# A change to a kernel

A Trainium2 kernel in Tile for eight cores. Each change is traced through the code before it is run; then its result is given, and at the end why.

## The inputs

From the reference program:

~~~python
D_MODEL = 1024
BATCH = 1
SEQ = 256
DEPTH = 2
CHUNK = 64
HEAD_DIM = 64
BLOCK_Q = 128
EPS = 1e-6
A_HEADS = 8
A_KV_HEADS = 2
WINDOW = 128
WINDOW_CHUNKS = WINDOW // CHUNK
B_HEADS = 8
C_HEADS = 8
N_BRANCHES = 3
A_Q = A_HEADS * HEAD_DIM
A_KV = A_KV_HEADS * HEAD_DIM
B_W = B_HEADS * HEAD_DIM
C_W = C_HEADS * HEAD_DIM
IN_SIZES = (A_Q, A_KV, A_KV, B_W, B_W, B_W, B_HEADS, C_W, C_W, C_W, N_BRANCHES * D_MODEL)
IN_COLS = sum(IN_SIZES)
FORGET_OFF = A_Q + 2 * A_KV + 3 * B_W
PEER_HEADS = 8
PEER_NKEYS = 128
PEER_EXPERTS = PEER_NKEYS * PEER_NKEYS
PEER_DKEY = 128
PEER_TOPK = 16
PEER_BLOCK = 128
ADA_PARTS = 6
kernel_name = "chunk_causal_hybrid_gated_mixers_peer"
_drawn_inputs = setup_float32
def setup_float32(seed: int = 0) -> dict:
    key = jax.random.key(0)
    ks = jax.random.split(key, 24)
    f32 = jnp.float32
    D, L = D_MODEL, DEPTH
    def nrm(k, shape, scale):
        return jax.random.normal(k, shape, f32) * scale
    col_scale = jnp.ones((IN_COLS,), f32).at[FORGET_OFF:FORGET_OFF + B_HEADS].set(0.1)
    return {
        'x': nrm(ks[0], (BATCH, SEQ, D), 1.0),
        'c': nrm(ks[1], (BATCH, D), 1.0),
        'w_ada': nrm(ks[2], (L, D, ADA_PARTS * D), 0.5 * D ** -0.5),
        'b_ada': nrm(ks[3], (L, ADA_PARTS * D), 0.02),
        'norm1_g': 1.0 + nrm(ks[4], (L, D), 0.02),
        'w_in': nrm(ks[5], (L, D, IN_COLS), D ** -0.5) * col_scale,
        'b_gate': nrm(ks[6], (L, N_BRANCHES, D), 0.02),
        'q_norm_a': 1.0 + nrm(ks[7], (L, HEAD_DIM), 0.02),
        'k_norm_a': 1.0 + nrm(ks[8], (L, HEAD_DIM), 0.02),
        'sinks': nrm(ks[9], (L, A_HEADS), 0.5),
        'q_norm_b': 1.0 + nrm(ks[10], (L, HEAD_DIM), 0.02),
        'k_norm_b': 1.0 + nrm(ks[11], (L, HEAD_DIM), 0.02),
        'b_forget': 2.0 + 4.0 * jax.random.uniform(ks[12], (L, B_HEADS), f32),
        'w_out_a': nrm(ks[13], (L, A_Q, D), A_Q ** -0.5),
        'w_out_b': nrm(ks[14], (L, B_W, D), B_W ** -0.5),
        'w_out_c': nrm(ks[15], (L, C_W, D), C_W ** -0.5),
        'w_out': nrm(ks[16], (L, D, D), D ** -0.5),
        'norm2_g': 1.0 + nrm(ks[17], (L, D), 0.02),
        'w_query': nrm(ks[18], (L, D, PEER_HEADS * PEER_DKEY), D ** -0.5),
        'q_norm_peer': 1.0 + nrm(ks[19], (L, PEER_DKEY), 0.02),
        'sub_keys_1': nrm(ks[20], (L, PEER_HEADS, PEER_NKEYS, PEER_DKEY // 2), (PEER_DKEY // 2) ** -0.5),
        'sub_keys_2': nrm(ks[21], (L, PEER_HEADS, PEER_NKEYS, PEER_DKEY // 2), (PEER_DKEY // 2) ** -0.5),
        'expert_u': nrm(ks[22], (L, PEER_EXPERTS, D), D ** -0.5),
        'expert_v': nrm(ks[23], (L, PEER_EXPERTS, D), 0.5),
    }
def setup_float32(seed=0):
    import zlib
    import numpy as np
    out = dict(_drawn_inputs(seed))
    spreads = {}
    factors = {'norm1_g': 5.408,
     'b_gate': 8.0,
     'q_norm_a': 8.0,
     'k_norm_a': 8.0,
     'sinks': 7.264,
     'q_norm_b': 8.0,
     'k_norm_b': 8.0,
     'norm2_g': 3.197,
     'q_norm_peer': 3.22}
    for name, (base, spread) in spreads.items():
        noise = np.random.default_rng([zlib.crc32(name.encode()), seed]).standard_normal(out[name].shape)
        drawn = base * np.exp(spread * noise) if base else spread * noise
        out[name] = jnp.asarray(drawn.astype(out[name].dtype))
    for name, factor in factors.items():
        out[name] = (out[name] * factor).astype(out[name].dtype)
    return out
def setup_inputs():
    return {k: jnp.asarray(v).astype(jnp.bfloat16) for k, v in setup_float32(0).items()}
~~~

## The kernel

This version passes the check below. Parts that the changes do not touch are left out, as marked.

~~~python
import numpy as np
import ml_dtypes
from concourse import mybir
import concourse.bass as bass
F32 = mybir.dt.float32
BF = mybir.dt.bfloat16
F16 = mybir.dt.float16
U32 = mybir.dt.uint32
AF = mybir.ActivationFunctionType
OP = mybir.AluOpType
AX = mybir.AxisListType
GROUPS = [list(range(8))]
EPS = 1e-6
D = 1024
# ... lines 15 to 26 left out
def _constants():
# ... lines 28 to 49 left out
    iota8 = np.repeat(np.arange(128, dtype=np.float32), 8)[None, :].repeat(128, 0)
# ... lines 51 to 57 left out
    c32 = np.concatenate([ident, triT, -np.ones((128, 128), np.float32)], 1)
    return pack, ab.astype(bf), c32, ident.astype(np.float16), iota8.astype(np.float16), np.concatenate([idx7, pos], 1).astype(np.uint32)
def kernel(tc, ins, outs):
    nc = tc.nc
    out = outs[0]
    V, S, P = nc.vector, nc.scalar, nc.tensor
    pack_np, ab_np, c32_np, id16_np, iota8_np, ints_np = _constants()
    d_pack = nc.inline_tensor(pack_np, name="cpack")
    d_ab = nc.inline_tensor(ab_np, name="cab")
    d_iota8 = nc.inline_tensor(iota8_np, name="ciota")
    d_c32 = nc.inline_tensor(c32_np, name="cc32")
    d_id16 = nc.inline_tensor(id16_np, name="cid16")
    d_ints = nc.inline_tensor(ints_np, name="cints")
    pid = nc.sync.partition_id()
    def ds(a, n):
        return bass.ds(a, n)
    import contextlib
    es = contextlib.ExitStack()
    with es:
        cst = es.enter_context(tc.sbuf_pool(name="cst", bufs=1))
        wts = es.enter_context(tc.sbuf_pool(name="wts", bufs=1))
        sb = es.enter_context(tc.sbuf_pool(name="sb", bufs=1))
# ... lines 80 to 87 stand in the diff
            kw = {} if bufs is None else {"bufs": bufs}
            return (pool or sb).tile(list(shape), dt, name=tag, tag=t, **kw)
        def pg(shape, dt=F32):
            return ps.tile(list(shape), dt, name="pg", tag="pg", bufs=4)
        def pu(shape, dt=F32):
            return ps.tile(list(shape), dt, name="pu", tag="pu", bufs=2)
        def pv(shape, dt=F32):
            return ps.tile(list(shape), dt, name="pv", tag="pv", bufs=2)
        def mm(o, l, r, start, stop, skip=False):
            P.matmul(o, lhsT=l, rhs=r, start=start, stop=stop, skip_group_check=skip)
        ET = mybir.EngineType
        es.enter_context(tc.manual_schedule(engines={ET.PE, ET.Activation, ET.DVE, ET.SP}))
        def xch(dst, src, **kw):
            with tc.collective(replica_groups=GROUPS, shared_outs=[dst], sems=1) as cc:
                (recv,) = cc.sems
                inc = cc.remote_dma_broadcast_einops(dst, src, remote_sem=recv, **kw)
                cc.wait_inc(recv, inc, acquire=[dst])
        W = [dict(), dict()]
        def load_c(l):
            w = wts.tile([128, 8, 128], BF, name="w_c", tag="w_c")
            src = ins["w_in"][l].rearrange("(k p) c -> p k c", p=128)
            nc.sync.dma_start(out=w[:, :, 0:64], in_=src[:, :, ds(pid * 64 + OFF_QC, 64)])
            nc.sync.dma_start(out=w[:, :, 64:128], in_=src[:, :, ds(pid * 64 + OFF_KC, 64)])
            return w
        def load_nat(l):
            w = wts.tile([128, 8, 449], BF, name="w_nat", tag="w_nat")
            src = ins["w_in"][l].rearrange("(k p) c -> p k c", p=128)
            kvh = nc.sync.snap(pid // 4)
            for c0, off in ((0, pid * 64 + OFF_QA), (64, kvh * 64 + OFF_KA), (128, pid * 64 + OFF_QB), (192, pid * 64 + OFF_KB),
                            (257, kvh * 64 + OFF_VA), (321, pid * 64 + OFF_VB), (385, pid * 64 + OFF_VC)):
                nc.sync.dma_start(out=w[:, :, c0:c0 + 64], in_=src[:, :, ds(off, 64)])
            nc.sync.dma_start(out=w[:, :, 256:257], in_=src[:, :, ds(pid + OFF_FB, 1)], allow_slow_non_contiguous=True)
            return w
        def load_gate(l):
            w = wts.tile([128, 8, 384], BF, name="w_gate", tag="w_gate")
            src = ins["w_in"][l].rearrange("(k p) c -> p k c", p=128)
            for b in range(3):
                nc.sync.dma_start(out=w[:, :, b * 128:(b + 1) * 128], in_=src[:, :, ds(pid * 128 + OFF_GL + b * 1024, 128)])
            return w
        def load_abc(l):
            w = wts.tile([64, 3, 8, 128], BF, name="w_abc", tag="w_abc")
            for b, n in enumerate(("w_out_a", "w_out_b", "w_out_c")):
                nc.sync.dma_start(out=w[:, b], in_=ins[n][l].rearrange("(h p) c -> p h c", p=64)[:, :, ds(pid * 128, 128)])
            return w
        def load_wo(l):
            w = wts.tile([128, 1024], BF, name="w_o", tag="w_o")
            nc.sync.dma_start(out=w[:], in_=ins["w_out"][l][ds(pid * 128, 128), :])
            return w
        def load_wq(l):
            w = wts.tile([128, 8, 128], BF, name="w_q", tag="w_q")
            nc.sync.dma_start(out=w[:], in_=ins["w_query"][l].rearrange("(k p) c -> p k c", p=128)[:, :, ds(pid * 128, 128)])
            kk = wts.tile([128, 2, 64], BF, name="kk", tag="kk")
# ... lines 140 to 153 stand in the diff
        def load_ada(i):
            l, base, per, off = ada_spec[i]
            t = wts.tile([128, 8, 256], BF, name="ada", tag="ada", bufs=2)
            nc.sync.dma_start(out=t[:], in_=wada[l].rearrange("(k p) c -> p k c", p=128)[:, :, ds(pid * per + base + off, 256)])
# ... lines 158 to 169 stand in the diff
        triT = cp[:, 512:640]
        cmask = cp[:, 640:1024]
        bmask = cp[:, 1024:1408]
        i16 = cp[:, 1408:1424]
        nones = cp[:, 1424:1552]
        id32, tri32, no32 = c32[:, 0:128], c32[:, 128:256], c32[:, 256:384]
# ... lines 176 to 194 stand in the diff
        nc.sync.dma_start(out=vr[54:60, :], in_=ins["b_ada"][1][ds(pid * 768, 768)].rearrange("(a b) -> a b", b=128))
        snk = tl([128, 2, 2], BF, "snk", cst)
# ... lines 197 to 215 stand in the diff
        V.memset(ones_1[:], 1.0)
        eps_t = tl([128, 1], F32, "eps_t", cst)
        V.memset(eps_t[:], EPS)
        one_t = tl([128, 1], F32, "one_t", cst)
        V.memset(one_t[:], 1.0)
        bds = [tl([128, 256], BF, "bd%d" % l) for l in range(2)]
        for l in range(2):
            V.memset(bds[l][:], 0.0)
# ... lines 224 to 229 stand in the diff
        def fill(n=1):
            for _ in range(n):
                flush()
                if fillers:
                    fillers.pop(0)()
        def add_u_fillers(l, uT, idx):
            for i in idx:
                for a in range(4):
                    def f(i=i, a=a):
                        u = W[l]["u"][i]
                        pt = pu([128, 8, 128], BF)
                        for k in range(8):
                            P.transpose(pt[:, k], u[:, a, k * 128:(k + 1) * 128], ident)
# ... lines 243 to 249 stand in the diff
        e_c = tl([128, 8], F32, "e_c")
        S.activation(e_c[:], c_sb[:], AF.Exp, scale=-1.0)
        V.tensor_scalar(e_c[:], e_c[:], 1.0, None, OP.add)
        V.reciprocal(e_c[:], e_c[:])
# ... lines 254 to 259 stand in the diff
        V.tensor_copy(vt0[:], vt_p[:, 0:18])
        def matvec(i, bias, dst):
            w = adas[i]
            p = pv([128, 2, 2])
            for j in range(2):
                for k in range(8):
                    mm(p[:, j], w[:, k, j * 128:(j + 1) * 128], sil[:, k], k == 0, k == 7)
            V.tensor_tensor(dst, p[:, :, 0], bias, OP.add)
            V.tensor_tensor(dst, p[:, :, 1], dst, OP.add)
        modA_s = tl([128, 2], F32, "modA_s", cst)
        matvec(0, vt0[:, 0:2], modA_s[:])
        modA = tl([128, 8, 2], F32, "modA", cst)
# ... lines 272 to 293 stand in the diff
        mods[0]["a1"], mods[0]["sh1"] = a1[:], mA[:, 0:8]
        hT0 = tl([128, 8, 256], F16, "hTm")
        hT0lo = tl([128, 8, 256], F16, "hTlo")
        for kt in range(8):
            h32 = tl([128, 256], F32, "h32", bufs=2)
            S.activation(h32[:], pts[kt // 2][:, kt % 2, :], AF.Identity, scale=mods[0]["a1"][:, kt:kt + 1], bias=mods[0]["sh1"][:, kt:kt + 1])
            V.tensor_copy(hT0[:, kt, :], h32[:])
            V.tensor_tensor(hT0lo[:, kt, :], h32[:], hT0[:, kt, :], OP.subtract)
        vt = tl([128, 60], F32, "vt", cst)
        n2g = vt[:, 18:34].rearrange("p (l k) -> p l k", l=2)
        nbg = tl([128, 6], F32, "nbg", cst)
# ... lines 305 to 343 left out
        def norm_own(a, sh):
            sq = tl([128, 8, 32], BF, "sq")
# ... lines 346 to 351 left out
            rs = tl([128, 32], F32, "rs")
# ... lines 353 to 356 left out
            V.tensor_tensor(ho[:], xa[:], bc_t(sh), OP.add)
            return ho
        def gather_h(ho):
            hT = tl([128, 8, 8, 32], F16, "hT")
            xch(hT[:].rearrange("p r k t -> p r (k t)"), ho[:].rearrange("p k t -> p (k t)"), repeat="R p f -> S p R f")
            return hT
        def keys(l):
            pk = pg([128, 128], BF)
            P.transpose(pk[:], W[l]["kk"][:].rearrange("p a d -> p (a d)"), ident)
            V.tensor_copy(bds[l][0:64, 0:128], pk[0:64, :])
            V.tensor_copy(bds[l][64:128, 128:256], pk[64:128, :])
        def mixers(l, hr, extra):
# ... lines 369 to 423 stand in the diff
            for b in range(2):
                S.copy(vv[:, b], nat[b][:, 257:449])
            fa = tl([128, 2], F32, "fa")
            S.activation(fa[:], fx[:], AF.Abs)
            S.activation(fa[:], fa[:], AF.Exp, scale=-1.0)
            S.activation(fa[:], fa[:], AF.Ln, bias=one_t[:])
            fill()
            qkT = tl([64, 4, 256], HT, "qkT")
            pqs = {}
            for i2 in (1, 0):
                pq = pg([64, 2, 256], HT)
# ... lines 435 to 443 left out
            S.activation(aT[:], pz[:], AF.Exp)
            nx = tl([128, 2], F32, "nx")
            V.tensor_scalar(nx[:], fx[:], -1.0, 0.0, OP.mult, OP.max)
            V.tensor_tensor(nx[:], nx[:], fa[:], OP.add)
            hi = tl([128, 2], F16, "lfhi")
            V.tensor_copy(hi[:], nx[:])
            lo = tl([128, 2], F16, "lflo")
            V.tensor_tensor(lo[:], nx[:], hi[:], OP.subtract)
            for i2 in (1, 0):
                V.tensor_scalar(qkT[:, 2 * i2], pqs[i2][:, 0], gqk[:, l, 2 * i2:2 * i2 + 1], None, OP.mult)
                S.activation(qkT[:, 2 * i2 + 1], pqs[i2][:, 1], AF.Copy, scale=gqk[:, l, 2 * i2 + 1:2 * i2 + 2])
                if i2 == 1:
# ... lines 456 to 461 stand in the diff
                py = pg([64, 256])
                mm(py[:], vv[:, 0, b * 64:(b + 1) * 64], aT_[:, 0:256], True, False)
# ... lines 464 to 469 stand in the diff
                pS = pg([128, 384])
                if b == 0:
                    mm(pS[:], ident, ab[:], True, False, True)
                else:
                    mm(pS[:], ident, bmask, True, False, True)
                    for i in range(2):
                        mm(pS[:], lf[:, 2 * i], tri3, False, False, True)
                        mm(pS[:, 256:384], lf[:, 2 * i + 1], tri3[:, 0:128], False, False, True)
# ... lines 478 to 484 stand in the diff
                nm = tl([128, 2], F32, "nm%d" % b)
                V.tensor_reduce(nm[:, 0:1], pSs[b][:, 0:128], AX.X, OP.max, negate=True)
                V.tensor_reduce(nm[:, 1:2], pSs[b][:, 128:384], AX.X, OP.max, negate=True)
                if b == 0:
                    V.tensor_scalar(nm[:], nm[:], nsn[:, l, 0:1], None, OP.min)
                pe = tl([128, 384], F16, "pe%d" % b)
                den = tl([128, 2], F32, "den%d" % b)
                S.activation(pe[:, 0:128], pSs[b][:, 0:128], AF.Exp, bias=nm[:, 0:1], accum_out=den[:, 0:1])
                S.activation(pe[:, 128:384], pSs[b][:, 128:384], AF.Exp, bias=nm[:, 1:2], accum_out=den[:, 1:2])
                if b == 0:
# ... lines 495 to 500 stand in the diff
                    V.tensor_tensor(den[:], den[:], es_[:], OP.add)
                V.reciprocal(den[:], den[:])
                V.tensor_scalar(pe[:, 0:128], pe[:, 0:128], den[:, 0:1], None, OP.mult)
                V.tensor_scalar(pe[:, 128:384], pe[:, 128:384], den[:, 1:2], None, OP.mult)
# ... lines 505 to 525 stand in the diff
            for n, b in enumerate((2, 1, 0)):
                p = pg([128, 256])
                for r in range(8):
                    mm(p[:], w["abc"][:, b, r], yd[b][:, r], r == 0, r == 7)
                V.tensor_tensor(acc[:] if n == 0 else tmp[:], p[:], gt[:, b], OP.mult)
# ... lines 531 to 537 stand in the diff
                p = pg([128, 2, 256])
                for i in range(2):
                    dt = 2 * d2 + i
                    mm(p[:, i], w["wo"][:, dt * 128:(dt + 1) * 128], mg[:], True, True)
                src = p[:].rearrange("p i (s t) -> p s i t", t=32)
                dst = wos[:, :, 2 * d2:2 * d2 + 2, :]
# ... lines 544 to 550 stand in the diff
                mm(po[:].rearrange("p k t -> p (k t)"), ident, wod[:, r], r == 0, r == 7)
            return po
        def resid(po, g):
            t = tl([128, 8, 32], F32, "rt")
            V.tensor_tensor(t[:], po[:], bc_t(g), OP.mult)
            V.tensor_tensor(xT[:], xT[:], t[:], OP.add)
        def peer(l, hT, uT, mid, fin):
            w = W[l]
            bd = bds[l]
            hk = lambda k: hT[:, :, k, :]
            act = [tl([128, 8, 8, 32], F16, "act%d" % i) for i in range(2)]
            up = []
            def u_mm(j2):
                p = pu([128, 2, 256])
                for j in range(2):
                    e0 = (2 * j2 + j) * 128
                    for k in range(8):
                        mm(p[:, j], uT[:, k, e0:e0 + 128], hk(k), k == 0, k == 7)
                up.append(p)
# ... lines 570 to 577 left out
            sq = tl([128, 256], F32, "sqq")
# ... lines 579 to 585 left out
            rq = tl([128, 2], F32, "rq")
# ... lines 587 to 589 left out
            for j2 in range(1, 6):
                u_mm(j2)
                u_act(j2 - 1)
            sc = tl([128, 4, 128], F32, "sc")
            V.scalar_tensor_tensor(sc[:].rearrange("p a n -> p (a n)").bitcast(U32), psc[:].rearrange("p b n -> p (b n)").bitcast(U32),
                                   0xFFFFFF80, ints[:, 0:512], OP.bitwise_and, OP.bitwise_or)
            v = tl([128, 4, 16], F32, "vtop")
            s2s = [tl([128, 128], F32, "sc2", bufs=4) for a in range(4)]
            for a in range(4):
                V.max(v[:, a, 0:8], sc[:, a])
            for a in range(4):
                V.match_replace(s2s[a][:], v[:, a, 0:8], sc[:, a], NEG)
# ... lines 602 to 607 stand in the diff
                                vb[:, b, 0, 0:4].unsqueeze(2).broadcast_to([128, 4, 16]),
                                vb[:, b, 1, :].unsqueeze(1).broadcast_to([128, 4, 16]), OP.add)
                V.tensor_tensor(cd[:, b, 64:100].rearrange("p (a c) -> p a c", c=3),
                                vb[:, b, 0, 4:16].unsqueeze(2).broadcast_to([128, 12, 3]),
                                vb[:, b, 1, 0:3].unsqueeze(1).broadcast_to([128, 12, 3]), OP.add)
            ce = tl([128, 2, 100], F32, "ce")
            V.scalar_tensor_tensor(ce[:].rearrange("p b n -> p (b n)").bitcast(U32), cd[:].rearrange("p b n -> p (b n)").bitcast(U32),
                                   0xFFFFFF00, ints[:, 512:712], OP.bitwise_and, OP.bitwise_or)
            T = tl([128, 2, 16], F32, "T16")
            s3s = [tl([128, 100], F32, "s3", bufs=2) for b in range(2)]
            for b in range(2):
                V.max(T[:, b, 0:8], ce[:, b])
            for b in range(2):
# ... lines 621 to 636 stand in the diff
            pf = tl([128, 2, 2, 16], F16, "pf")
# ... lines 638 to 662 stand in the diff
            xch(kd[:], ks[:].rearrange("p s q t -> p s (q t)"), rearrange="R p S f -> S (R p) f")
            u_act(5)
            u_mm(7)
# ... lines 666 to 671 stand in the diff
                t0 = 8 * ch
                oh2 = tl([128, 128, 8], F16, "oh2", bufs=2)
                V.tensor_tensor(oh2[:], iota8[:], kd[:, 32 + t0:40 + t0].unsqueeze(1).broadcast_to([128, 128, 8]), OP.is_equal)
                oh1 = tl([128, 128, 8], F16, "oh1", bufs=2)
                V.tensor_tensor(oh1[:], iota8[:], kd[:, t0:t0 + 8].unsqueeze(1).broadcast_to([128, 128, 8]), OP.is_equal)
                V.tensor_tensor(oh1[:], oh1[:], kd[:, 64 + t0:72 + t0].unsqueeze(1).broadcast_to([128, 128, 8]), OP.mult)
                for q in range(2):
                    pG = pg([128, 4, 128])
                    for t in range(4):
                        mm(pG[:, t], oh2[:, :, 4 * q + t], oh1[:, :, 4 * q + t], True, True)
                    tt = (t0 + 4 * q) % 16
                    S.copy(Gs[ch // 2][:, :, :, tt:tt + 4].rearrange("p s i t -> p t (s i)"), pG[:])
# ... lines 684 to 701 left out
            for h in range(2):
                pos = tl([128, 8, 8, 16], F16, "pos%d" % h)
                for dq in range(2):
                    p = pv([128, 4, 128])
                    for j in range(16):
                        for dt in range(4):
                            d0 = (4 * dq + dt) * 128
                            mm(p[:, dt], w["v"][:, j, d0:d0 + 128], act[j // 8][:, j % 8, :, 16 * h:16 * h + 16], j == 0 and dt == 0, j == 15, True)
                    (V.tensor_copy if dq == 0 else S.copy)(pos[:, :, 4 * dq:4 * dq + 4, :].rearrange("p s k t -> p k s t"), p[:].rearrange("p k (s t) -> p k s t", t=16))
                    if h == 1 and dq == 0:
                        reduce_half(0)
                xch(pod[h][:], pos[:].rearrange("p s k t -> p s (k t)"), rearrange="R p S f -> S p R f")
            reduce_half(1)
        ias = tl([128, 16, 16], F16, "ias", cst)
        V.tensor_copy(ias[:], i16.unsqueeze(2).broadcast_to([128, 16, 16]))
        uTs = [None, None]
        def new_uT(l, idx):
# ... lines 719 to 740 stand in the diff
        ho = norm_own(mods[0]["a2"], mods[0]["sh2"])
        h2T = gather_h(ho)
# ... lines 743 to 752 stand in the diff
            xch(mp1[:], mp1_s[:], repeat="R p f -> S p R f")
        peer(0, h2T, uTs[0], mid0, lambda h: None)
# ... lines 755 to 761 stand in the diff
        hr = gather_h(ho)
        fill(2)
        def extra1():
            keys(1)
            for i in range(2):
                load_u(1, 2 + i)
        po = mixers(1, hr, extra1)
# ... lines 769 to 775 left out
        def fin1(h):
            if not xall:
                xall.append(wts.tile([16, 2, 8, 1024], BF, name="xall", tag="uT"))
            xb = tl([128, 8, 16], BF, "xb%d" % h)
            V.tensor_copy(xb[:], xT[:, :, 16 * h:16 * h + 16])
            pt = pg([16, 8, 128], BF)
# ... lines 782 to 790 left out
~~~

## The check

Each version is built for the chip and then run in the instruction-level simulator with its race detector on. The run must end, and the outputs must be finite and agree with the reference within bounds. A version can fail by a data race, a semaphore race, a deadlock, NaN or inf, wrong values, a read of memory that it has not written, or a refusal by the build. The simulator fills memory that was never written with NaN and refuses most reads of bytes that still belong to an earlier tile. Tile gives a tile its slot at its first write; tiles of one tag take their slots in the order in which the code first writes them, while other ready work may be reordered; a deadlock over slots is found when the kernel is built.

## Change 1, to the kernel above

~~~diff
--- before.py
+++ after.py
@@ -80,8 +80,8 @@
         ps = es.enter_context(tc.psum_pool(name="ps", bufs=1))
         shared = {"yd0": "ya", "yd1": "yb", "yd2": "yc", "act0": "ya", "act1": "yb", "xnat": "yb",
                   "Gs0": "yc", "Gs1": "ha", "hTm": "ha", "hTlo": "gb", "Gd0": "ga", "Gd1": "gb", "wos": "gb", "wod": "yc",
-                  "pos0": "oh1", "pos1": "oh1", "pod0": "sqn", "pod1": "qkc", "qkT": "hT", "junk": "sc", "xo0": "sc", "xo1": "qkn"}
-        nbuf = {"oh1": 2}
+                  "pos0": "oh1", "pos1": "oh1", "pod0": "sqn", "ibx": "sqn", "eq": "oh2", "wrm": "mgacc", "pod1": "qkc", "qkT": "hT", "junk": "sc", "xo0": "sc", "xo1": "qkn"}
+        nbuf = {"oh1": 2, "oh2": 2}
         def tl(shape, dt, tag, pool=None, bufs=None):
             t = shared.get(tag, tag)
             bufs = nbuf.get(t, bufs)
@@ -140,14 +140,25 @@
             nc.sync.dma_start(out=kk[:, 0], in_=ins["sub_keys_1"][l, 0])
             nc.sync.dma_start(out=kk[:, 1], in_=ins["sub_keys_2"][l, 0])
             return w, kk
+        bulk = []
+        def bulk_dma(**kw):
+            i = nc.sync.dma_start(**kw).ins
+            if len(bulk) >= 2:
+                tc.add_manual_dep(i, bulk[-2].name, mybir.DependencyInfo(mybir.DependencyClass.Sync, mybir.DependencyReason.DATA),
+                                  reason="few bulk loads in flight")
+            bulk.append(i)
         def load_u(l, i):
             u = wts.tile([128, 4, 1024], BF, name="u_st", tag="u_st", bufs=2)
-            nc.sync.dma_start(out=u[:], in_=ins["expert_u"][l, 512 * i:512 * (i + 1), :].rearrange("(a p) d -> p a d", p=128))
+            for q in range(2):
+                e0 = 512 * i + 256 * q
+                bulk_dma(out=u[:, 2 * q:2 * q + 2], in_=ins["expert_u"][l, e0:e0 + 256, :].rearrange("(a p) d -> p a d", p=128))
             W[l].setdefault("u", []).append(u)
         def load_v(l, i):
             if i == 0:
                 W[l]["v"] = wts.tile([128, 16, 1024], BF, name="v_w", tag="v_w")
-            nc.sync.dma_start(out=W[l]["v"][:, 4 * i:4 * i + 4], in_=ins["expert_v"][l, 512 * i:512 * (i + 1), :].rearrange("(a p) d -> p a d", p=128))
+            for q in range(2):
+                j = 4 * i + 2 * q
+                bulk_dma(out=W[l]["v"][:, j:j + 2], in_=ins["expert_v"][l, 128 * j:128 * j + 256, :].rearrange("(a p) d -> p a d", p=128))
         wada = ins["w_ada"]
         ada_spec = [(0, 0, 256, 0), (0, 2048, 512, 0), (0, 2048, 512, 256), (1, 0, 768, 0), (1, 0, 768, 256), (1, 0, 768, 512)]
         adas = []
@@ -158,12 +169,11 @@
             adas.append(t)
         S.preload_act_table_set("natural_log_exp_and_others")
         cp = tl([128, pack_np.shape[1]], BF, "cp", cst)
-        nc.scalar.dma_start(out=cp[:], in_=d_pack[:, :])
         c32 = tl([128, 384], F32, "c32", cst)
-        nc.scalar.dma_start(out=c32[:], in_=d_c32[:, :])
         vr = tl([64, 128], BF, "vr", cst)
         V.memset(vr[:], 0.0)
-        nc.scalar.dma_start(out=vr[2:18, :], in_=ins["norm1_g"][:, :].rearrange("l (a b) -> (l a) b", b=128))
+        wrm = tl([128, 512], BF, "wrm")
+        V.memset(wrm[:], 0.0)
         id16 = tl([128, 128], F16, "id16", cst)
         ident = cp[:, 0:128]
         tri3 = cp[:, 128:512]
@@ -176,19 +186,25 @@
         c_sb = tl([128, 8], BF, "c_sb", cst)
         nc.sync.dma_start(out=c_sb[:], in_=ins["c"][0].rearrange("(k p) -> p k", p=128),
                           allow_slow_non_contiguous=True)
+        xnat = tl([128, 2, 1024], BF, "xnat")
+        xsn = wts.tile([128, 2, 1024], F32, name="xsn", tag="u_st", bufs=2)
+        nc.scalar.dma_start(out=xnat[:], in_=ins["x"][0].rearrange("(b p) d -> p b d", p=128))
+        nc.scalar.dma_start(out=c32[:], in_=d_c32[:, :])
         load_ada(0)
         nc.sync.dma_start(out=vr[0:2, :], in_=ins["b_ada"][0][ds(pid * 256, 256)].rearrange("(a b) -> a b", b=128))
-        xnat = tl([128, 2, 1024], BF, "xnat")
-        nc.sync.dma_start(out=xnat[:], in_=ins["x"][0].rearrange("(b p) d -> p b d", p=128))
+        nc.gpsimd.dma_start(out=vr[2:18, :], in_=ins["norm1_g"][:, :].rearrange("l (a b) -> (l a) b", b=128))
+        nc.gpsimd.dma_start(out=cp[:, 0:128], in_=d_pack[:, 0:128])
         W[0]["c"] = load_c(0)
         W[0]["nat"] = load_nat(0)
-        nc.scalar.dma_start(out=id16[:], in_=d_id16[:, :])
-        nc.scalar.dma_start(out=vr[18:34, :], in_=ins["norm2_g"][:, :].rearrange("l (a b) -> (l a) b", b=128))
-        nc.scalar.dma_start(out=vr[40:42, :], in_=ins["q_norm_peer"][:, :])
+        nc.sync.dma_start(out=cp[:, 128:], in_=d_pack[:, 128:])
+        nc.gpsimd.dma_start(out=vr[18:34, :], in_=ins["norm2_g"][:, :].rearrange("l (a b) -> (l a) b", b=128))
+        nc.gpsimd.dma_start(out=vr[40:42, :], in_=ins["q_norm_peer"][:, :])
         for i, n in enumerate(("q_norm_a", "k_norm_a", "q_norm_b", "k_norm_b")):
-            nc.scalar.dma_start(out=vr[42 + 2 * i:44 + 2 * i, 0:64], in_=ins[n][:, :])
+            nc.gpsimd.dma_start(out=vr[42 + 2 * i:44 + 2 * i, 0:64], in_=ins[n][:, :])
         ab = tl([128, 384], BF, "ab", cst)
         nc.sync.dma_start(out=ab[:], in_=d_ab[ds(pid, 1), :, :].rearrange("o p k -> p (o k)"))
+        xown = tl([32, 1024], BF, "xown", cst)
+        nc.sync.dma_start(out=xown[:], in_=ins["x"][0][ds(pid * 32, 32), :])
         for l in range(2):
             nc.sync.dma_start(out=vr[34 + 3 * l:37 + 3 * l, :], in_=ins["b_gate"][l][:, ds(pid * 128, 128)])
         nc.sync.dma_start(out=vr[50:54, :], in_=ins["b_ada"][0][ds(pid * 512 + 2048, 512)].rearrange("(a b) -> a b", b=128))
@@ -197,19 +213,13 @@
         for l in range(2):
             nc.sync.dma_start(out=snk[:, l, 0:1], in_=ins["sinks"][l:l + 1, ds(pid, 1)].partition_broadcast(128))
             nc.sync.dma_start(out=snk[:, l, 1:2], in_=ins["b_forget"][l:l + 1, ds(pid, 1)].partition_broadcast(128))
-        xown = tl([32, 1024], BF, "xown", cst)
-        nc.sync.dma_start(out=xown[:], in_=ins["x"][0][ds(pid * 32, 32), :])
+        nc.sync.dma_start(out=id16[:], in_=d_id16[:, :])
         W[0]["gate"] = load_gate(0)
-        load_ada(1)
-        load_u(0, 0)
-        W[0]["abc"] = load_abc(0)
-        W[0]["wo"] = load_wo(0)
-        load_ada(2)
-        W[0]["wq"], W[0]["kk"] = load_wq(0)
-        ints = tl([128, ints_np.shape[1]], U32, "ints", cst)
-        nc.sync.dma_start(out=ints[:], in_=d_ints[:, :])
-        iota8 = tl([128, 128, 8], F16, "iota8", cst)
-        nc.sync.dma_start(out=iota8[:], in_=d_iota8[:, :].rearrange("p (i t) -> p i t", t=8))
+        def warm(n):
+            wp = ps.tile([128, 512], F32, name="pu", tag="pu", bufs=2)
+            for _ in range(n):
+                mm(wp[:], wrm[:, 0:128], wrm[:], True, True)
+        warm(16)
         ones_r = tl([128, 128], BF, "ones_r", cst)
         V.memset(ones_r[:], 1.0 / 1024.0)
         ones_1 = tl([128, 1], F32, "ones_1", cst)
@@ -224,6 +234,7 @@
         pend = []
         fillers = []
         nev = [0]
+        act_only = [False]
         def flush():
             while pend:
                 pend.pop(0)()
@@ -243,7 +254,7 @@
                         e0 = (4 * i + a) * 128
                         def ev():
                             nev[0] += 1
-                            (V.tensor_copy if nev[0] % 2 else S.copy)(uT[:, :, e0:e0 + 128], pt[:])
+                            (V.tensor_copy if nev[0] % 2 and not act_only[0] else S.copy)(uT[:, :, e0:e0 + 128], pt[:])
                         pend.append(ev)
                     fillers.append(f)
         sil = tl([128, 8, 2], F16, "sil", cst)
@@ -254,6 +265,34 @@
         V.tensor_tensor(e_c[:], e_c[:], c_sb[:], OP.mult)
         V.tensor_copy(sil[:, :, 0], e_c[:])
         V.tensor_tensor(sil[:, :, 1], e_c[:], sil[:, :, 0], OP.subtract)
+        junk = tl([128, 1024], BF, "junk")
+        ss0 = tl([128, 2], F32, "ss0")
+        r0 = tl([128, 2], F32, "r0")
+        for b in range(2):
+            S.activation(junk[:], xnat[:, b], AF.Square, accum_out=ss0[:, b:b + 1])
+            S.activation(r0[:, b:b + 1], ss0[:, b:b + 1], AF.Ln, scale=1.0 / D, bias=eps_t[:])
+            S.activation(r0[:, b:b + 1], r0[:, b:b + 1], AF.Exp, scale=-0.5)
+            V.tensor_scalar(xsn[:, b], xnat[:, b], r0[:, b:b + 1], None, OP.mult)
+        pts = []
+        for kq in range(4):
+            pt = pg([128, 2, 256])
+            for k in range(2):
+                for b in range(2):
+                    P.transpose(pt[:, k, b * 128:(b + 1) * 128], xsn[:, b, (kq * 2 + k) * 128:(kq * 2 + k + 1) * 128], id32)
+            pts.append(pt)
+        load_ada(1)
+        load_u(0, 0)
+        W[0]["abc"] = load_abc(0)
+        W[0]["wo"] = load_wo(0)
+        load_ada(2)
+        load_u(0, 1)
+        W[0]["wq"], W[0]["kk"] = load_wq(0)
+        ints = tl([128, ints_np.shape[1]], U32, "ints", cst)
+        nc.sync.dma_start(out=ints[:], in_=d_ints[:, :])
+        iota8 = tl([128, 128, 8], F16, "iota8", cst)
+        nc.sync.dma_start(out=iota8[:], in_=d_iota8[:, :].rearrange("p (i t) -> p i t", t=8))
+        load_ada(3)
+        load_ada(4)
         vt_p = pv([128, 64], BF)
         P.transpose(vt_p[:, 0:18], vr[0:18, :], cp[0:18, 0:18])
         vt0 = tl([128, 18], F32, "vt0", cst)
@@ -272,22 +311,6 @@
         xch(modA[:], modA_s[:], repeat="R p f -> S p R f")
         mA = modA[:].rearrange("p r j -> p (r j)")
         n1g = vt0[:, 2:18].rearrange("p (l k) -> p l k", l=2)
-        junk = tl([128, 1024], BF, "junk")
-        ss0 = tl([128, 2], F32, "ss0")
-        r0 = tl([128, 2], F32, "r0")
-        xsn = wts.tile([128, 2, 1024], F32, name="xsn", tag="u_st", bufs=2)
-        for b in range(2):
-            S.activation(junk[:], xnat[:, b], AF.Square, accum_out=ss0[:, b:b + 1])
-            S.activation(r0[:, b:b + 1], ss0[:, b:b + 1], AF.Ln, scale=1.0 / D, bias=eps_t[:])
-            S.activation(r0[:, b:b + 1], r0[:, b:b + 1], AF.Exp, scale=-0.5)
-            V.tensor_scalar(xsn[:, b], xnat[:, b], r0[:, b:b + 1], None, OP.mult)
-        pts = []
-        for kq in range(4):
-            pt = pg([128, 2, 256])
-            for k in range(2):
-                for b in range(2):
-                    P.transpose(pt[:, k, b * 128:(b + 1) * 128], xsn[:, b, (kq * 2 + k) * 128:(kq * 2 + k + 1) * 128], id32)
-            pts.append(pt)
         mods = [dict(), dict()]
         a1 = tl([128, 8], F32, "a1_0", cst)
         V.scalar_tensor_tensor(a1[:], mA[:, 8:16], 1.0, n1g[:, 0], OP.add, OP.mult)
@@ -369,55 +392,57 @@
             w = W[l]
             HT = F32 if l == 0 else F16
             idh = id32 if l == 0 else id16
-            pc = pv([64, 2, 256])
+            pc = pv([128, 256])
             if l == 0:
                 nat = [pu([128, 449]) for b in range(2)]
                 for k in range(8):
                     for i, h_ in enumerate((hT0, hT0lo)):
-                        for j in range(2):
-                            mm(pc[:, j], w["c"][:, k, j * 64:(j + 1) * 64], h_[:, k, :], k + i + j == 0, k == 7 and i == 1, True)
+                        mm(pc[:], w["c"][:, k, :], h_[:, k, :], k + i == 0, k == 7 and i == 1, True)
                         n = 449 if i == 0 else 257
                         for b in range(2):
                             mm(nat[b][:, 0:n], h_[:, k, 128 * b:128 * b + 128], w["nat"][:, k, 0:n], k + i == 0, k == 7 and i == 1, True)
                 hg = lambda k: hT0[:, k, :]
                 small_vectors()
+                early0()
             else:
                 hT = tl([128, 8, 256], F16, "hTm")
                 for q in range(2):
                     V.tensor_copy(hT[:, :, q * 128:(q + 1) * 128].rearrange("p k (r t) -> p r k t", t=32), hr[:, 4 * q:4 * q + 4])
                 for k in range(8):
-                    for j in range(2):
-                        mm(pc[:, j], w["c"][:, k, j * 64:(j + 1) * 64], hr[:, :, k, :], k + j == 0, k == 7, True)
+                    mm(pc[:], w["c"][:, k, :], hr[:, :, k, :], k == 0, k == 7)
                 nat = [pg([128, 449]) for b in range(2)]
-                for b in range(2):
-                    for k in range(8):
-                        mm(nat[b][:], hT[:, k, 128 * b:128 * b + 128], w["nat"][:, k, :], k == 0, k == 7)
+                for k in range(8):
+                    mm(nat[0][:], hT[:, k, 0:128], w["nat"][:, k, :], k == 0, k == 7)
                 hg = lambda k: hT[:, k, :]
             qkc = tl([64, 2, 256], HT, "qkc")
-            S.activation(qkc[:], pc[:], AF.Copy, scale=8.0 ** -0.5)
+            S.activation(qkc[:, 0], pc[0:64, :], AF.Copy, scale=8.0 ** -0.5)
+            V.tensor_scalar(qkc[:, 1], pc[64:128, :], 8.0 ** -0.5, None, OP.mult)
             pz = pv([128, 384])
             mm(pz[:], ident, cmask, True, False, True)
             mm(pz[:, 0:256], qkc[:, 1, 0:128], qkc[:, 0, :], False, False, True)
             mm(pz[:, 256:384], qkc[:, 1, 128:256], qkc[:, 0, 128:256], False, False, True)
+            if l == 1:
+                for k in range(8):
+                    mm(nat[1][:], hT[:, k, 128:256], w["nat"][:, k, :], k == 0, k == 7)
             az = tl([128, 384], F32, "az")
             sq = tl([128, 2, 256], F32, "sqn")
-            for b in range(2):
+            ss = tl([128, 2, 4], F32, "ssn")
+            rs = tl([128, 2, 4], F32, "rsn")
+            qk = tl([128, 2, 4, 64], HT, "qkn")
+            fx = tl([128, 2], F32, "fx")
+            def norm_b(b):
                 S.activation(sq[:, b], nat[b][:, 0:256], AF.Square)
-            ss = tl([128, 2, 4], F32, "ssn")
-            V.tensor_reduce(ss[:], sq[:].rearrange("p b (g d) -> p b g d", d=64), AX.X, OP.add)
-            fx = tl([128, 2], F32, "fx")
-            for b in range(2):
+                V.tensor_reduce(ss[:, b], sq[:, b].rearrange("p (g d) -> p g d", d=64), AX.X, OP.add)
                 V.tensor_scalar(fx[:, b:b + 1], nat[b][:, 256:257], snf[:, l, 1:2], None, OP.add)
+                S.activation(rs[:, b], ss[:, b], AF.Ln, scale=1.0 / 64, bias=eps_t[:])
+                S.activation(rs[:, b], rs[:, b], AF.Exp, scale=-0.5)
+                V.tensor_tensor(qk[:, b], nat[b][:, 0:256].rearrange("p (g d) -> p g d", d=64),
+                                rs[:, b].unsqueeze(2).broadcast_to([128, 4, 64]), OP.mult)
+            norm_b(0)
             S.activation(az[:], pz[:], AF.Abs)
-            rs = tl([128, 2, 4], F32, "rsn")
-            S.activation(rs[:], ss[:], AF.Ln, scale=1.0 / 64, bias=eps_t[:])
-            S.activation(rs[:], rs[:], AF.Exp, scale=-0.5)
             S.activation(az[:], az[:], AF.Exp, scale=-1.0)
             S.activation(az[:], az[:], AF.Ln, bias=one_t[:])
-            qk = tl([128, 2, 4, 64], HT, "qkn")
-            for b in range(2):
-                V.tensor_tensor(qk[:, b], nat[b][:, 0:256].rearrange("p (g d) -> p g d", d=64),
-                                rs[:, b].unsqueeze(2).broadcast_to([128, 4, 64]), OP.mult)
+            norm_b(1)
             lr = tl([128, 384], HT, "lr")
             V.scalar_tensor_tensor(lr[:], pz[:], 0.0, az[:], OP.max, OP.add)
             vv = tl([128, 2, 192], F16, "vv")
@@ -456,6 +481,16 @@
                     lf = tl([128, 4, 128], F16, "lf")
                     V.tensor_copy(lf[:, 0:2], hi[:].unsqueeze(2).broadcast_to([128, 2, 128]))
                     V.tensor_copy(lf[:, 2:4], lo[:].unsqueeze(2).broadcast_to([128, 2, 128]))
+            gt = tl([128, 3, 256], F32, "gt")
+            def gate_mm(b):
+                p = pv([128, 256])
+                for k in range(8):
+                    mm(p[:], w["gate"][:, k, b * 128:(b + 1) * 128], hg(k), k == 0, k == 7)
+                return p
+            def gate_act(b, p):
+                S.activation(gt[:, b], p[:], AF.Exp, scale=-1.0, bias=nbg[:, 3 * l + b:3 * l + b + 1])
+                S.activation(gt[:, b], gt[:, b], AF.Ln, bias=one_t[:])
+                S.activation(gt[:, b], gt[:, b], AF.Exp, scale=-1.0)
             ys = [tl([64, 256], F16, "ys%d" % b) for b in range(3)]
             yd = [tl([64, 8, 256], F16, "yd%d" % b) for b in range(3)]
             def pv_mul(b, aT_):
@@ -464,6 +499,7 @@
                 mm(py[:, 128:256], vv[:, 1, b * 64:(b + 1) * 64], aT_[:, 256:384], False, True)
                 return py
             py = pv_mul(2, aT)
+            gp = [None] * 3
             pSs, nms, pes, dens, pTs = {}, {}, {}, {}, {}
             for b in (1, 0):
                 q, kx = qkT[:, 2 * b], qkT[:, 2 * b + 1]
@@ -478,7 +514,8 @@
                 mm(pS[:, 0:128], q[:, 0:128], kx[:, 0:128], False, False, True)
                 mm(pS[:, 128:384], q[:, 128:256], kx[:, 0:256], False, True, True)
                 pSs[b] = pS
-                fill()
+            gp[2] = gate_mm(2)
+            gp[1] = gate_mm(1)
             V.tensor_copy(ys[2][:], py[:])
             xch(yd[2][:], ys[2][:], repeat="R p f -> S p R f")
             for b in (1, 0):
@@ -495,6 +532,7 @@
                     es_ = tl([128, 2], F32, "es")
                     S.activation(es_[:], nm[:], AF.Exp, bias=snf[:, l, 0:1])
                 nms[b], pes[b], dens[b] = nm, pe, den
+            fill()
             for b in (1, 0):
                 pe, den = pes[b], dens[b]
                 if b == 0:
@@ -505,21 +543,20 @@
                 pT = pg([128, 384], F16)
                 for i in range(3):
                     P.transpose(pT[:, i * 128:(i + 1) * 128], pe[:, i * 128:(i + 1) * 128], id16)
-                fill()
                 pT_s = tl([128, 384], F16, "pTs%d" % b)
                 S.copy(pT_s[:], pT[:])
                 py = pv_mul(b, pT_s)
                 V.tensor_copy(ys[b][:], py[:])
                 xch(yd[b][:], ys[b][:], repeat="R p f -> S p R f")
-            gt = tl([128, 3, 256], F32, "gt")
-            for b in (2, 1, 0):
-                p = pv([128, 256])
-                for k in range(8):
-                    mm(p[:], w["gate"][:, k, b * 128:(b + 1) * 128], hg(k), k == 0, k == 7)
-                S.activation(gt[:, b], p[:], AF.Exp, scale=-1.0, bias=nbg[:, 3 * l + b:3 * l + b + 1])
-                S.activation(gt[:, b], gt[:, b], AF.Ln, bias=one_t[:])
-                S.activation(gt[:, b], gt[:, b], AF.Exp, scale=-1.0)
+                if b == 1:
+                    fill()
+                    gate_act(2, gp[2])
+                    gp[0] = gate_mm(0)
+                else:
+                    gate_act(1, gp[1])
+                    gate_act(0, gp[0])
             extra()
+            fill()
             mg = tl([128, 256], F16, "mg")
             acc = tl([128, 256], F32, "mgacc")
             tmp = tl([128, 256], F32, "mgtmp")
@@ -531,7 +568,7 @@
                 if n:
                     V.tensor_tensor(mg[:] if n == 2 else acc[:], acc[:], tmp[:], OP.add)
                 if n < 2:
-                    fill(2)
+                    fill(1)
             flush()
             wos = tl([128, 8, 8, 32], F16, "wos")
             for d2 in range(4):
@@ -544,7 +581,7 @@
                 (V.tensor_copy if d2 % 2 == 0 else S.copy)(dst, src)
             wod = tl([128, 8, 256], F16, "wod")
             xch(wod[:], wos[:].rearrange("p s k t -> p s (k t)"), rearrange="R p S f -> S p R f")
-            fill(2)
+            fill(3)
             flush()
             po = pg([128, 8, 32])
             for r in range(8):
@@ -602,6 +639,11 @@
             for a in range(4):
                 V.max(v[:, a, 8:16], s2s[a][:])
             vb = v[:].rearrange("p (b h) s -> p b h s", h=2)
+            itab = tl([128, 4, 16], U32, "itab")
+            V.tensor_scalar(itab[:], v[:].bitcast(U32), 0x7F, None, OP.bitwise_and)
+            ibx = tl([128, 4, 16, 16], F16, "ibx")
+            for h in range(2):
+                S.copy(ibx[:, 2 * h:2 * h + 2], itab[:].rearrange("p (b h) a -> p h b a", h=2)[:, h].unsqueeze(3).broadcast_to([128, 2, 16, 16]))
             cd = tl([128, 2, 100], F32, "cd")
             for b in range(2):
                 V.tensor_tensor(cd[:, b, 0:64].rearrange("p (a c) -> p a c", c=16),
@@ -621,16 +663,12 @@
                 V.match_replace(s3s[b][:], T[:, b, 0:8], ce[:, b], NEG)
             for b in range(2):
                 V.max(T[:, b, 8:16], s3s[b][:])
+            G_ = nc.gpsimd
             dT = tl([128, 2, 16], F32, "dT")
-            V.tensor_tensor(dT[:], T[:], T[:, :, 0:1].broadcast_to([128, 2, 16]), OP.subtract)
-            V.tensor_tensor(dT[:], dT[:], rq[:].unsqueeze(2).broadcast_to([128, 2, 16]), OP.mult)
+            G_.tensor_tensor(dT[:], T[:], T[:, :, 0:1].broadcast_to([128, 2, 16]), OP.subtract)
+            G_.tensor_tensor(dT[:], dT[:], rq[:].unsqueeze(2).broadcast_to([128, 2, 16]), OP.mult)
             S.activation(dT[:], dT[:], AF.Tanh, scale=0.5)
-            u_mm(6)
-            itab = tl([128, 4, 16], U32, "itab")
-            V.tensor_scalar(itab[:], v[:].bitcast(U32), 0x7F, None, OP.bitwise_and)
-            itf = tl([128, 4, 16], F16, "itf")
-            V.tensor_copy(itf[:], itab[:])
-            itb = itf[:].rearrange("p (b h) s -> p b h s", h=2)
+            G_.tensor_scalar(dT[:], dT[:], -1.0, 1.0, OP.mult, OP.add)
             pab = tl([128, 2, 2, 16], U32, "pab")
             V.tensor_scalar(pab[:, 0], T[:].bitcast(U32), 0xF0, 4, OP.bitwise_and, OP.logical_shift_right)
             V.tensor_scalar(pab[:, 1], T[:].bitcast(U32), 0xF, None, OP.bitwise_and)
@@ -638,25 +676,25 @@
             V.tensor_copy(pf[:], pab[:])
             pk = tl([128, 2, 3, 16], F16, "pk")
             ppk = pg([16, 3, 256], F16)
-            for h in range(2):
-                eq = tl([128, 2, 16, 16], F16, "eq", bufs=2)
-                V.tensor_tensor(eq[:], pf[:, h].unsqueeze(2).broadcast_to([128, 2, 16, 16]),
-                                ias[:].unsqueeze(1).broadcast_to([128, 2, 16, 16]), OP.is_equal)
-                V.tensor_tensor(eq[:], eq[:], itb[:, :, h].unsqueeze(3).broadcast_to([128, 2, 16, 16]), OP.mult)
-                for n in (8, 4, 2):
-                    V.tensor_tensor(eq[:, :, 0:n], eq[:, :, 0:n], eq[:, :, n:2 * n], OP.add)
-                V.tensor_tensor(pk[:, :, h, :], eq[:, :, 0], eq[:, :, 1], OP.add)
-                for b in range(2):
-                    P.transpose(ppk[:, h, b * 128:(b + 1) * 128], pk[:, b, h, :], id16)
-            V.tensor_scalar(dT[:], dT[:], -1.0, 1.0, OP.mult, OP.add)
+            eq = tl([128, 4, 16, 16], F16, "eq")
+            V.tensor_tensor(eq[:], pf[:].rearrange("p h b s -> p (h b) s").unsqueeze(2).broadcast_to([128, 4, 16, 16]),
+                            ias[:].unsqueeze(1).broadcast_to([128, 4, 16, 16]), OP.is_equal)
+            V.tensor_tensor(eq[:], eq[:], ibx[:], OP.mult)
+            for n in (8, 4, 2):
+                V.tensor_tensor(eq[:, :, 0:n], eq[:, :, 0:n], eq[:, :, n:2 * n], OP.add)
+            ev = eq[:].rearrange("p (h b) a s -> p b h a s", h=2)
+            for b in range(2):
+                V.tensor_tensor(pk[:, b, 0:2, :], ev[:, b, :, 0], ev[:, b, :, 1], OP.add)
             V.reciprocal(dT[:], dT[:])
             V.tensor_scalar(dT[:], dT[:], 2.0, -1.0, OP.mult, OP.add)
             sm = tl([128, 2], F32, "smx")
             V.tensor_reduce(sm[:], dT[:], AX.X, OP.add)
             V.reciprocal(sm[:], sm[:])
             V.tensor_tensor(pk[:, :, 2, :], dT[:], sm[:].unsqueeze(2).broadcast_to([128, 2, 16]), OP.mult)
-            for b in range(2):
-                P.transpose(ppk[:, 2, b * 128:(b + 1) * 128], pk[:, b, 2, :], id16)
+            for q in range(3):
+                for b in range(2):
+                    P.transpose(ppk[:, q, b * 128:(b + 1) * 128], pk[:, b, q, :], id16)
+            u_mm(6)
             ks = tl([16, 8, 3, 32], F16, "ks")
             V.tensor_copy(ks[:], ppk[:].rearrange("p q (s t) -> p s q t", s=8))
             kd = tl([128, 96], F16, "kd")
@@ -666,6 +704,10 @@
             u_act(6)
             u_act(7)
             mid()
+            act_only[0] = True
+            fill(2)
+            flush()
+            act_only[0] = False
             Gs = [tl([128, 8, 16, 16], F16, "Gs%d" % h) for h in range(2)]
             Gd = [tl([128, 8, 256], F16, "Gd%d" % h) for h in range(2)]
             for ch in range(4):
@@ -719,22 +761,18 @@
             if uTs[l] is None:
                 uTs[l] = wts.tile([128, 8, 2048], BF, name="uT", tag="uT")
             add_u_fillers(l, uTs[l], idx)
-        load_u(0, 1)
         new_uT(0, range(4))
         def extra0():
+            keys(0)
+        def early0():
             matvec(1, vt[:, 50:52], mp0_s[:, 0:2])
             matvec(2, vt[:, 52:54], mp0_s[:, 2:4])
             xch(mp0[:], mp0_s[:], repeat="R p f -> S p R f")
-            keys(0)
-            for i in range(2):
-                load_u(0, 2 + i)
-            for i in range(3, 6):
-                load_ada(i)
-            W[1]["c"] = load_c(1)
-            W[1]["nat"] = load_nat(1)
-            W[1]["gate"] = load_gate(1)
-            for i in range(4):
-                load_v(0, i)
+        for i in range(2):
+            load_u(0, 2 + i)
+        load_ada(5)
+        for i in range(4):
+            load_v(0, i)
         po = mixers(0, None, extra0)
         mods0()
         resid(po, mods[0]["g1"])
@@ -743,10 +781,14 @@
         while fillers:
             fill()
         flush()
+        new_uT(1, range(4))
+        load_u(1, 0)
+        load_u(1, 1)
+        W[1]["c"] = load_c(1)
+        W[1]["nat"] = load_nat(1)
+        W[1]["gate"] = load_gate(1)
         W[1]["abc"] = load_abc(1)
         W[1]["wo"] = load_wo(1)
-        load_u(1, 0)
-        load_u(1, 1)
         def mid0():
             for i in range(3):
                 matvec(3 + i, vt[:, 54 + 2 * i:56 + 2 * i], mp1_s[:, 2 * i:2 * i + 2])
@@ -755,7 +797,6 @@
         W[1]["wq"], W[1]["kk"] = load_wq(1)
         for i in range(4):
             load_v(1, i)
-        new_uT(1, range(4))
         S.preload_act_table_set("natural_log_exp_and_others")
         mods1()
         ho = norm_own(mods[1]["a1"], mods[1]["sh1"])
~~~

### Trace

1. The diff, hunk by hunk.
- `shared`: `ibx` joins tag `sqn`, `eq` joins `oh2` (2 slots), `wrm` joins `mgacc`.
- `bulk_dma`: halves the `load_u`/`load_v` transfers and adds a Sync dependency on the load two earlier.
- Setup: constants, norms and `x` change queue; `cp` is loaded in two pieces; `warm(16)` writes a `pu` tile.
- `act_only` steers evictions. The `xsn`/`pts` block and several loads, `load_ada(3)` and `load_ada(4)` among them, move.
- `mixers`: `pc` becomes [128,256]; `norm_b`; `nat[1]` later in layer 1; gate matmuls earlier on `pv`; `fill` moved; `early0` after `small_vectors`.
- `peer`: `ibx`, one `eq` over four groups, `dT` partly on GpSimd, `u_mm(6)` later, `fill(2)` after `mid()`.
- Tail: `load_u(0,2)`, `load_u(0,3)`, `load_ada(5)` and `load_v(0,*)` before `mixers(0)`; `new_uT(1)` and layer-1 loads before `peer(0)`.

2. Shared tags. `sqn` is 2*256*4 = 2048 B; `ibx` is 4*16*16*2 = 2048 B. The order is `sq` (mixers), `ibx`, `pod0`, then `sq` of layer 1. `ibx` is last read at `V.tensor_tensor(eq[:], eq[:], ibx[:], OP.mult)`, ahead of `xch(pod[h][:]...)`. `eq` is 2048 B, as is `oh2` (128*8*2). `wrm` is 512*2 = 1024 B, as is `mgacc` (256*4). No size grows, and each earlier tenant has finished reading before the next needs the slot.

3. Bulk dependency: can it point forward? Trip 1 and trip 2 add none; trip 3 names `bulk[-2]`, which is load 1; the last names the load two before. All are on SP in code order, so every edge points backwards. Each half covers 256 rows: `u[:, 2q:2q+2]` from 512i+256q, and `v` block j from row 128j. For i=3, q=1 the rows are 1792 to 2047. The halves join exactly.

4. Setup. `cp[:, 0:128]` and `cp[:, 128:]` together cover the tile. The `vr` rows needed by `vt_p` are 0:18: rows 0:2 from SP, 2:18 from GpSimd, over the memset. `wrm` is memset before `warm`; `wp` is written and never read, so its slot frees after matmul 16. `pts` takes all four `pg` slots; until the `hT0` activations the printed setup work uses `pv` (`vt_p`, `matvec`). `eps_t` is set before the moved `Ln`, and `c32` is loaded before `id32` is used.

5. Is there a cycle through SP? `u_st` has two slots: `xsn` 0, u0 1, u1 0 after the `xsn` transposes. `ada` has two: ada2 waits for `matvec(0)`, ada3 for `matvec(1)`, ada4 for `matvec(2)`, ada5 for `matvec(3)`, which is inside `mid0`. SP therefore stands at `load_ada(5)` until `peer(0)` reaches `mid()`.
What PE needs before that was issued earlier: ada1, ada2, `abc`, `wo`, `wq`, ada3, ada4, u0 to u3. `load_v(0)` and `load_u(1,0)` come after, and their consumers come after `matvec(3)`.
Do the exchanges use SP? The old `extra0` also issued `load_ada(5)`, waiting on `matvec(3)`, ahead of `xch(wod...)` and `gather_h`, which must finish before `mid0`. An exchange issued on SP would have locked that passing version, so exchanges do not queue there.

6. Fillers in layer 0. `load_u(0,2)` needs fillers 1 to 4. `fill` runs after `fa`, after the exponentials, in `b == 1`, and after `extra()`: four trips, none needing u2. Then come two trips in the merge and three after `wod`; trip 9 is the first to read u2, whose slot freed after trip 4. u3 takes u1's slot after trip 8. No cycle.
Layer 1: two in `peer(0)`, two after `gather_h`, three before `extra1()` make seven; trip 8 reads u1, and trip 9 reads u[2] after `load_u(1, 2)` has appended it. The total before the left-out lines is 2+2+9 = 13; the old count was 2+5+4+2 = 13 as well, so the three left over are drained by the same unseen lines.

7. The early fills in `peer(0)` write `uTs[1]`, tag `uT`, one slot. `uTs[0]` is last read by `u_mm(7)`, issued before `mid()`. The `pu` tiles of `u_mm(6)` and `u_mm(7)` are read by `u_act(6)` and `u_act(7)`, also earlier. Two transposes, two `S.copy`, then `flush()`: two slots suffice.

8. PSUM in `mixers`. `pv` has two slots. `pc` holds one through `early0`; `matvec(1)` takes the other, DVE reads it, and `matvec(2)` takes it again from the free pool. `pz` is consumed by `S.activation(aT[:], pz[:], AF.Exp)` before `gp[2]` and `gp[1]` take both slots. `gate_act(2, gp[2])` precedes `gate_mm(0)`, so that third tile finds a slot. For `pg` in layer 1, `nat` takes two and `pq` two; `nat` is consumed by `norm_b` and `vv`, and `py`, `pS`, `pS` follow in freed slots.

9. `pc` as [128,256]: columns 0:64 of `w_c` are q and 64:128 are k, so k lands on partitions 64 to 127. `V.tensor_scalar(qkc[:, 1], pc[64:128, :]...)` reads one PSUM operand at partition 64 and writes partition 0. Could ScalarE on `pc[0:64]` collide? The quadrants differ, and the Trainium skill's PSUM page finds different quadrants of one bank clean. In its VectorE page, differing start quadrants of input and output only hold the instruction. The start flag is `k + i == 0`, once per tile; `stop` is at the last pair.

10. `early0` writes `mp0_s` after `small_vectors()` has filled `vt`; `adas[1]` and `adas[2]` exist. `mods0()` reads `mp0` after mixers. The definition of `early0` precedes the call `mixers(0, ...)`.

11. Expert selection indices. `ibx[:, 2h:2h+2]` holds (h b), a, s from `itab` with (b h) a. `eq` is ordered (h b), a, s through `pf`, which is stored h, b. The halving over 8, 4, 2 leaves a = 0, 1; `ev[:, b, :, 0]` is [h, s] and fills `pk[:, b, 0:2, :]`. These are the old values. All six transposes into `ppk` follow the `pk` writes.

12. GpSimd operands: `T`, `rq` and `dT` are tiles made by `tl`, hence SBUF, so the ban on PSUM is respected. The chain 1 - tanh, reciprocal, 2x - 1 is unchanged. Each op keeps its own partitions and Tile places its semaphores. `S.copy` reads integers up to 127 as U32 into F16, exact there; the Trainium skill does not list ScalarE's integer inputs explicitly.

13. Weighing. No cycle, missing writer or misplaced index has appeared. The riskiest new access is the early write of `uTs[1]` in `peer(0)`, closed by `u_mm(7)` standing before `mid()`; next is SP held at `load_ada(5)`, closed by `matvec(3)` needing only earlier loads. Some doubt remains over the builder's handling of the manual dependency and of the U32 copy. The forecast is a pass.

Verdict before the run: it passes the check (chance of passing: 82 in 100).

### Result

The version passed the check.

## Why change 1 passed

A near version deadlocked:

~~~text
concourse.bass_interp.DeadlockException: Deadlock detected!
Tile ada_176 (needed by I-177, InstDMACopy from kernel.py::168) is waiting for a slot of tag 'ada' (without tag= or offset=, a tile's tag is its name) of pool 'wts' (bufs=2); all of that tag's slots are held by ada_123, ada_165.
If the tiles on a line above must be live at the same time, raise bufs= for their tag or give some of them another tag.
Core 0, ins I-179, InstDMACopy from kernel.py::145 deadlocked waiting for instruction I-177, InstDMACopy from kernel.py::168 to start in instruction I-179
[cut]
~~~

From that version to this one:

~~~diff
--- before.py
+++ after.py
@@ -188,4 +188,5 @@
                           allow_slow_non_contiguous=True)
         xnat = tl([128, 2, 1024], BF, "xnat")
+        xsn = wts.tile([128, 2, 1024], F32, name="xsn", tag="u_st", bufs=2)
         nc.scalar.dma_start(out=xnat[:], in_=ins["x"][0].rearrange("(b p) d -> p b d", p=128))
         nc.scalar.dma_start(out=c32[:], in_=d_c32[:, :])
@@ -215,17 +216,4 @@
         nc.sync.dma_start(out=id16[:], in_=d_id16[:, :])
         W[0]["gate"] = load_gate(0)
-        load_ada(1)
-        load_u(0, 0)
-        W[0]["abc"] = load_abc(0)
-        W[0]["wo"] = load_wo(0)
-        load_ada(2)
-        load_u(0, 1)
-        W[0]["wq"], W[0]["kk"] = load_wq(0)
-        ints = tl([128, ints_np.shape[1]], U32, "ints", cst)
-        nc.sync.dma_start(out=ints[:], in_=d_ints[:, :])
-        iota8 = tl([128, 128, 8], F16, "iota8", cst)
-        nc.sync.dma_start(out=iota8[:], in_=d_iota8[:, :].rearrange("p (i t) -> p i t", t=8))
-        load_ada(3)
-        load_ada(4)
         def warm(n):
             wp = ps.tile([128, 512], F32, name="pu", tag="pu", bufs=2)
@@ -281,5 +269,4 @@
         ss0 = tl([128, 2], F32, "ss0")
         r0 = tl([128, 2], F32, "r0")
-        xsn = wts.tile([128, 2, 1024], F32, name="xsn", tag="u_st", bufs=2)
         for b in range(2):
             S.activation(junk[:], xnat[:, b], AF.Square, accum_out=ss0[:, b:b + 1])
@@ -294,4 +281,17 @@
                     P.transpose(pt[:, k, b * 128:(b + 1) * 128], xsn[:, b, (kq * 2 + k) * 128:(kq * 2 + k + 1) * 128], id32)
             pts.append(pt)
+        load_ada(1)
+        load_u(0, 0)
+        W[0]["abc"] = load_abc(0)
+        W[0]["wo"] = load_wo(0)
+        load_ada(2)
+        load_u(0, 1)
+        W[0]["wq"], W[0]["kk"] = load_wq(0)
+        ints = tl([128, ints_np.shape[1]], U32, "ints", cst)
+        nc.sync.dma_start(out=ints[:], in_=d_ints[:, :])
+        iota8 = tl([128, 128, 8], F16, "iota8", cst)
+        nc.sync.dma_start(out=iota8[:], in_=d_iota8[:, :].rearrange("p (i t) -> p i t", t=8))
+        load_ada(3)
+        load_ada(4)
         vt_p = pv([128, 64], BF)
         P.transpose(vt_p[:, 0:18], vr[0:18, :], cp[0:18, 0:18])
~~~

The easiest place to break was the order of first writes in tag `u_st` (two slots) against the `ada` loads on SP. Here `xsn` is written by `V.tensor_scalar(xsn[:, b], ...)` and transposed into `pts` before `load_ada(1)`, `load_u(0, 0)`, `load_ada(2)` and `load_u(0, 1)` stand in the code. Tag order is then `xsn`, u0, u1, and u1 takes the slot of `xsn` after its transposes. The `ada` slot for `load_ada(2)` comes free at `matvec(0)`, which on PE follows those transposes and needs no later SP load.

The near version put these loads before `warm`, ahead of the first write of `xsn`. Tag order became u0, u1, `xsn`. Its message says `ada_176` waits while `ada_123` and `ada_165` hold both slots: line 168 is the DMA of `load_ada`, and with I-179 a bulk load just behind it, this is ada2 behind ada0 and ada1. `matvec(0)` would free ada0, but it sits behind the transposes of `xsn`. `xsn` must follow u1, and u1's bulk load (I-179, from line 145 in `bulk_dma`) is behind I-177 on SP. Even with u1 loaded, `xsn` would need u0 freed by fillers run in `mixers`.

The deciding rule, slot at first write and code order within a tag, comes from the stated check; the message confirms the `ada` wait. Moving the `wts.tile(...)` call of `xsn` by itself changes nothing.

The trace in hindsight. Step 5 decided it: "xsn 0, u0 1, u1 0 after the `xsn` transposes" and ada2 after `matvec(0)` are the two waits that stay acyclic. It did not spell out that `xsn` must be written before `load_u(0, 1)`.

Step 7 miscounts the transposes: "Two transposes, two `S.copy`". Each filler runs `for k in range(8)`, so `fill(2)` issues sixteen transposes into two `pu` tiles; the slot argument stands.

Step 9 misstates the rule on held instructions: each operand's start quadrant is compared with that of earlier Vector instructions, not the input's with the output's. Its conclusion stands, since an instruction whose one tensor input is in PSUM is neither party to the hang described there.

Step 10 rests on left-out bodies of `small_vectors` and `mods0`. The filler counts of step 6, 13 and 13, recount correctly, but the draining of the last three rests on unseen lines, as it said.

The pass settles in the simulator the doubts on the manual dependency and the U32 copy; the chip is not run.

To carry over. When loads are moved earlier on an in-order queue, list for each shared tag the first writes in code order, and check that no tile's slot waits for PE work that itself needs a tile later in that order.
